# A change to a kernel

A Trainium2 kernel in Tile. Each change is traced through the code before it is run; then its result is given, and at the end why.

## The inputs

From the reference program:

~~~python
D_MODEL = 2048
BATCH = 1
SEQ = 512
DEPTH = 1
N_MIXERS = 2
GRID_W = 64
N_HEADS = 16
HEAD_DIM = D_MODEL // N_HEADS
WIN_H_MAX = 8
WIN_W = 16
CONV_WIDTH = 31
D_FF = 4 * D_MODEL
N_CONV_LAYERS = (DEPTH + N_MIXERS - 1) // N_MIXERS
N_NA_LAYERS = DEPTH // N_MIXERS
NORM_EPS = 1e-5
kernel_name = "hybrid_conformer_natten_encoder"
_drawn_inputs = setup_inputs
def setup_inputs(seed: int = 0) -> dict:
    key = jax.random.key(seed)
    ks = jax.random.split(key, 24)
    def nrm(k, shape, scale):
        return jax.random.normal(k, shape, jnp.float32) * scale
    d = D_MODEL
    return {
        "x": nrm(ks[0], (BATCH, SEQ, d), 1.0),
        "norm_mix_g": 1.0 + nrm(ks[1], (DEPTH, d), 0.02),
        "norm_ffn_g": 1.0 + nrm(ks[2], (DEPTH, d), 0.02),
        "final_norm_g": 1.0 + nrm(ks[3], (d,), 0.02),
        "conv_w_pw1": nrm(ks[4], (N_CONV_LAYERS, d, 2 * d), d ** -0.5),
        "conv_b_pw1": nrm(ks[5], (N_CONV_LAYERS, 2 * d), 0.02),
        "conv_w_dw": nrm(ks[6], (N_CONV_LAYERS, CONV_WIDTH, d), CONV_WIDTH ** -0.5),
        "conv_b_dw": nrm(ks[7], (N_CONV_LAYERS, d), 0.02),
        "conv_ln_g": 1.0 + nrm(ks[8], (N_CONV_LAYERS, d), 0.02),
        "conv_ln_b": nrm(ks[9], (N_CONV_LAYERS, d), 0.02),
        "conv_w_pw2": nrm(ks[10], (N_CONV_LAYERS, d, d), d ** -0.5),
        "conv_b_pw2": nrm(ks[11], (N_CONV_LAYERS, d), 0.02),
        "na_w_qkv": nrm(ks[12], (N_NA_LAYERS, d, 3 * d), d ** -0.5),
        "na_b_qkv": nrm(ks[13], (N_NA_LAYERS, 3 * d), 0.02),
        "na_rpb": nrm(ks[14], (N_NA_LAYERS, N_HEADS, 2 * WIN_H_MAX - 1, 2 * WIN_W - 1), 0.1),
        "na_w_o": nrm(ks[15], (N_NA_LAYERS, d, d), d ** -0.5),
        "na_b_o": nrm(ks[16], (N_NA_LAYERS, d), 0.02),
        "ffn_w_up": nrm(ks[17], (DEPTH, d, D_FF), d ** -0.5),
        "ffn_w_down": nrm(ks[18], (DEPTH, D_FF, d), D_FF ** -0.5),
    }
def setup_inputs(seed=0):
    import zlib
    import numpy as np
    out = dict(_drawn_inputs(seed))
    spreads = {}
    factors = {'norm_mix_g': 4.394,
     'norm_ffn_g': 3.32,
     'final_norm_g': 8.683,
     'conv_b_pw1': 4.394,
     'conv_ln_g': 4.199,
     'conv_ln_b': 4.88,
     'conv_b_pw2': 3.203,
     'conv_b_dw': 7.13}
    for name, (base, spread) in spreads.items():
        noise = np.random.default_rng([zlib.crc32(name.encode()), seed]).standard_normal(out[name].shape)
        drawn = base * np.exp(spread * noise) if base else spread * noise
        out[name] = __import__('jax').numpy.asarray(drawn.astype(out[name].dtype))
    for name, factor in factors.items():
        out[name] = (out[name] * factor).astype(out[name].dtype)
    return out
~~~

## The kernel

This version passes the check below.

~~~python
from contextlib import ExitStack
import concourse.bass as bass
import concourse.tile as tile
from concourse import mybir
from concourse.masks import make_identity
from concourse._compat import with_exitstack
F32 = mybir.dt.float32
F32R = mybir.dt.float32r
AF = mybir.ActivationFunctionType
ALU = mybir.AluOpType
PSUM = bass.MemoryType.PSUM
P = 128
T = 512
D = 2048
DFF = 8192
NK = D // P
CW = 31
HALF = CW // 2
UW = T + CW - 1
EPS = 1e-5
C_GMIX, C_GFFN, C_GFIN, C_BA, C_BG, C_BDW, C_LNG, C_LNB, C_BPW2 = (16 * i for i in range(9))
HT = T // 2
EDGE = HT + 16
WBUFS = 3
FORM_AT = {(0, 2): 6, (1, 0): 7}
FIRST_UNITS = [(u, p) for u in range(2) for p in range(3)] + [(0, 3), (1, 3)]
POOL_TAPS = [5, 5, 6, 5] * 3 + [6, 5, 9]
LAST_POOL, LAST_PE = (7, 7), (7, 12)
PE_TAPS = max(LAST_PE)
SHIFT_FROM = 2
WARM = 8
FIRST_POOL = 8
SUM_AT, SCALE_AT = (0, 15), (1, 13)
PE_AT = 4
SPLIT_AT = (1, 4)
NEXT_AT = 7
LN_AT = ((0, 1, 0), (0, 2, 0), (0, 2, 3))
LN_FIRST = (3, 6)
UNIT = 256
N_UNITS = DFF // UNIT
FIN_POOL = (4, 8), ()
@with_exitstack
def conformer_layer(ctx: ExitStack, tc: tile.TileContext, xT, vecs, wdw, w1, w2, wupb, wdn, outT):
    nc = tc.nc
    const = ctx.enter_context(tc.tile_pool(name="const", bufs=1))
    acts = ctx.enter_context(tc.tile_pool(name="acts", bufs=1))
    wpool = ctx.enter_context(tc.tile_pool(name="wpool", bufs=WBUFS))
    pp = ctx.enter_context(tc.tile_pool(name="pp", bufs=1, space=PSUM))
    ctx.enter_context(tc.manual_schedule(engines={mybir.EngineType.PE}))
    vec = const.tile([P, 144], F32, name="vec")
    ones = const.tile([P, P], F32, name="ones")
    nc.vector.memset(ones, 1.0)
    ident = const.tile([P, P], F32, name="ident")
    make_identity(nc, ident)
    tiny = const.tile([P, 1], F32, name="tiny")
    nc.scalar.activation(out=tiny, in_=ones[:, 0:1], func=AF.Sigmoid)
    invd = const.tile([P, 2], F32, name="invd")
    nc.vector.memset(invd[:, 0:1], 1.0 / D)
    nc.vector.memset(invd[:, 1:2], -1.0 / D)
    nmean = const.tile([P, P], F32, name="nmean")
    nc.vector.memset(nmean, -1.0 / P)
    mhalf = const.tile([P, 4], F32, name="mhalf")
    nc.vector.memset(mhalf, -0.5)
    slots = [acts.tile([P, 7, T], F32R, name=f"slot{i}") for i in range(5)]
    def hl(k):
        return tuple(slots[n // 7][:, n % 7, :] for n in (2 * k, 2 * k + 1))
    def col(base, k):
        return vec[:, base + k : base + k + 1]
    pieces = []
    w1v = w1.rearrange("(k p) (s c) -> p s k c", p=P, s=2)
    for k in range(0, NK, 2):
        pieces.append((w1v[:, :, k : k + 2, 0 : 2 * P], [P, 2, 2, 2 * P]))
    for j in range(2, NK):
        for k in range(0, NK, 4):
            pieces.append((w1v[:, :, k : k + 4, j * P : (j + 1) * P], [P, 2, 4, P]))
    n_p1 = len(pieces)
    def wide(w, r0, c0):
        pieces.append((w[r0 : r0 + 2 * P, c0 : c0 + 512].rearrange("(k p) c -> p k c", p=P), [P, 2, 512]))
    for g in range(4):
        for k in range(0, NK, 2):
            wide(w2, k * P, g * 512)
    BLOCKS = [P, 2, 4, P]
    piece_of = {}
    def up_piece(u, p):
        piece_of[u, p] = len(pieces)
        pieces.append((wupb[u, p], BLOCKS))
    def down_pieces(units):
        for g in range(4):
            for u in units:
                wide(wdn, u * UNIT, g * 512)
    jobs = [("up", FIRST_UNITS)]
    for u in range(2, N_UNITS):
        jobs.append(("up", [(u, p) for p in range(4)]))
        if u % 2 == 0 and 2 <= u < N_UNITS - 2:
            jobs.append(("down", (u - 2, u - 1)))
    jobs.append(("down", tuple(range(N_UNITS - 4, N_UNITS))))
    for kind, what in jobs:
        if kind == "up":
            for u, p in what:
                up_piece(u, p)
        else:
            down_pieces(what)
    raws, prepped = {}, {}
    state = {"raw": 0, "prep": 0}
    def fetch(upto):
        while state["raw"] < min(upto, len(pieces)):
            i = state["raw"]
            src, shape = pieces[i]
            r = wtile(i, "wr", F32)
            if i < n_p1:
                for s in range(2):
                    nc.sync.dma_start(out=r[:, s], in_=src[:, s])
            elif shape is BLOCKS:
                nc.sync.dma_start(out=r.rearrange("p a b c -> p (a b c)"), in_=src)
            else:
                nc.sync.dma_start(out=r, in_=src)
            raws[i] = r
            state["raw"] += 1
    def home(i, tag):
        if i == n_p1 and tag != "wr":
            return ph1, tag, 1
        if (i < n_p1 and i % 4 == 3) or i == n_p1 + 4:
            return ph1, tag + "4", 1
        return wpool, tag, WBUFS
    def wtile(i, tag, dtype, shape=None):
        pool, tag, bufs = home(i, tag)
        return pool.tile(shape or pieces[i][1], dtype, tag=tag, name=f"{tag}{i}", bufs=bufs)
    def split_hi(i):
        r = raws[i]
        if i == len(pieces) - 1:
            prepped[i] = slots[1][:, 0:2], slots[1][:, 2:4]
        else:
            prepped[i] = wtile(i, "wh", F32R), wtile(i, "wl", F32R)
        nc.scalar.copy(out=prepped[i][0], in_=r)
    def split_lo(i, eng):
        r = raws.pop(i)
        hi, lo = prepped[i]
        eng.tensor_tensor(out=lo, in0=r, in1=hi.bitcast(F32), op=ALU.subtract)
    def split_blocks(i):
        r = raws.pop(i)
        s = wpool.tile(BLOCKS, F32, tag="ws", name=f"ws{i}", bufs=2)
        hr, hs = (wpool.tile([P, 2, n, P], F32R, tag="wh", name=f"wh{i}_{n}", bufs=WBUFS) for n in (3, 4))
        lr, ls = (wpool.tile([P, 2, n, P], F32R, tag="wl", name=f"wl{i}_{n}", bufs=WBUFS) for n in (3, 4))
        prepped[i] = (hr, lr), (hs, ls)
        nc.scalar.copy(out=hr, in_=r[:, :, 1:4])
        nc.vector.tensor_tensor(
            out=s[:, :, 0:2], in0=r[:, :, 1:3], in1=r[:, :, 0:1].to_broadcast([P, 2, 2, P]), op=ALU.add
        )
        nc.vector.tensor_add(out=s[:, :, 2], in0=s[:, :, 0], in1=r[:, :, 2])
        nc.vector.tensor_add(out=s[:, :, 3], in0=s[:, :, 2], in1=r[:, :, 3])
        nc.vector.tensor_tensor(out=lr, in0=r[:, :, 1:4], in1=hr.bitcast(F32), op=ALU.subtract)
        nc.scalar.copy(out=hs, in_=s)
        nc.vector.tensor_tensor(out=ls, in0=s, in1=hs.bitcast(F32), op=ALU.subtract)
    def prep(upto):
        fetch(upto + 2)
        while state["prep"] < min(upto, len(pieces)):
            i = state["prep"]
            state["prep"] += 1
            if pieces[i][1] is BLOCKS:
                split_blocks(i)
                continue
            split_hi(i)
            split_lo(i, nc.gpsimd if FIRST_POOL <= i < n_p1 else nc.vector)
    def mm3(out, wh, wl, xh, xl, start, stop, **kw):
        nc.tensor.matmul(out, lhsT=wh, rhs=xh, start=start, stop=False, **kw)
        nc.tensor.matmul(out, lhsT=wh, rhs=xl, start=False, stop=False, **kw)
        nc.tensor.matmul(out, lhsT=wl, rhs=xh, start=False, stop=stop, **kw)
    banks_of = {"mm": 4, "x": 3, "y": 1}
    def bank(tag, name):
        return pp.tile([P, T], F32, tag=tag, name=name, bufs=banks_of[tag])
    def diag(r, name, pool):
        n = r.shape[1]
        tag, bufs = ("diag", 2) if pool is ph1 else ("z", 3)
        dg = pool.tile([P, 4, P], F32, tag=tag, name=f"dg_{name}", bufs=bufs)[:, 0:n]
        nc.vector.tensor_tensor(
            out=dg,
            in0=ident[:, None, :].to_broadcast([P, n, P]),
            in1=r[:, :, None].to_broadcast([P, n, P]),
            op=ALU.mult,
        )
        return dg
    def spread(dg, out, start=True):
        nc.tensor.matmul(
            out, lhsT=ones, rhs=dg.rearrange("p a b -> p (a b)"), start=start, stop=True, skip_group_check=True
        )
        return out
    def colsum(b, c0, parts, t0, n, first, last, neg=0):
        for i, part in enumerate(parts):
            for t in range(n):
                nc.tensor.matmul(
                    b[:, c0 + t : c0 + t + 1],
                    lhsT=part[:, t0 + t * P : t0 + (t + 1) * P],
                    rhs=invd[:, neg : neg + 1],
                    start=first and i == 0 and t == 0,
                    stop=last and i == len(parts) - 1,
                    skip_group_check=True,
                )
    def rms_scale(b, name, pool, n=4):
        ms = pool.tile([P, n], F32, tag=f"ms{n}", name=f"ms_{name}", bufs=2)
        nc.vector.tensor_scalar_add(out=ms, in0=b[:, 0:n], scalar1=EPS)
        r = pool.tile([P, n], F32, tag=f"rr{n}", name=f"rr_{name}", bufs=2)
        nc.gpsimd.tensor_tensor(out=r, in0=ms, in1=mhalf[:, 0:n], op=ALU.pow)
        return diag(r, name, pool)
    p1 = ExitStack()
    ph1 = p1.enter_context(tc.tile_pool(name="ph1", bufs=2, reuse_waits="tile"))
    warm = bank("y", "warm")
    for _ in range(WARM):
        nc.tensor.matmul(warm[:, 0:P], lhsT=ones, rhs=ones, start=True, stop=True)
    xg = [ph1.tile([P, 4, T], F32, tag=f"v{g}", name=f"x{g}", bufs=1) for g in range(4)]
    def load_x(k, n=1):
        nc.sync.dma_start(
            out=xg[k // 4][:, k % 4 : k % 4 + n, :],
            in_=xT[k * P : (k + n) * P].rearrange("(k p) t -> p k t", p=P),
        )
    nc.scalar.dma_start(out=vec, in_=vecs)
    for i in range(8):
        raws[i] = wtile(i, "wr", F32)
        prepped[i] = wtile(i, "wh", F32R), wtile(i, "wl", F32R)
        if i < 2:
            for kk in range(2):
                load_x(2 * i + kk)
                nc.sync.dma_start(out=raws[i][:, :, kk], in_=pieces[i][0][:, :, kk])
        else:
            for s in range(2):
                nc.sync.dma_start(out=raws[i][:, s], in_=pieces[i][0][:, s])
            load_x(2 * i, 2)
    state["raw"] = state["prep"] = 8
    wd = ph1.tile([P, NK, CW], F32, name="wd", bufs=1)
    nc.sync.dma_start(out=wd, in_=wdw)
    ubuf = [ph1.tile([P, UW], F32, tag=f"u{i}", name=f"u{i}", bufs=1) for i in range(3)]
    for u in ubuf:
        nc.gpsimd.memset(u[:, 0:HALF], 0.0)
        nc.gpsimd.memset(u[:, HALF + T : UW], 0.0)
    def x_of(k):
        return xg[k // 4][:, k % 4, :]
    def split_scaled(k, src, g):
        hi, lo = hl(k)
        nc.scalar.activation(out=hi, in_=src, func=AF.Copy, scale=g)
        nc.vector.scalar_tensor_tensor(
            out=lo, in0=src, scalar=g, in1=hi.bitcast(F32), op0=ALU.mult, op1=ALU.subtract
        )
        return hi, lo
    ah, al = [None] * NK, [None] * NK
    ssp = bank("x", "ssx")
    ss = ph1.tile([P, T], F32, tag="S", name="ss", bufs=1)
    sqx = {}
    def square_x(k):
        sqx[k] = ph1.tile([P, T], F32, tag=("sq", "vt")[len(sqx) % 2], name=f"sqx{k}")
        nc.scalar.activation(out=sqx[k], in_=x_of(k), func=AF.Square)
    def add_x(k):
        if k == 0:
            nc.vector.tensor_copy(out=ssp, in_=sqx[k])
        else:
            nc.vector.tensor_add(out=ss if k == NK - 1 else ssp, in0=sqx[k], in1=ssp)
    ordered = {mybir.EngineType.DVE, mybir.EngineType.Activation, mybir.EngineType.Pool}
    with tc.manual_schedule(engines=ordered):
        for k in range(NK):
            ah[k], al[k] = split_scaled(k, x_of(k), col(C_GMIX, k))
            i, kk = divmod(k, 2)
            if i < 2 or kk == 0:
                part = slice(kk, kk + 1 + (i > 1))
                r, (hi, lo) = raws[i][:, :, part], prepped[i]
                nc.scalar.copy(out=hi[:, :, part], in_=r)
                nc.vector.tensor_tensor(
                    out=lo[:, :, part], in0=r, in1=hi[:, :, part].bitcast(F32), op=ALU.subtract
                )
            square_x(k)
            if k:
                add_x(k - 1)
        add_x(NK - 1)
    for i in range(8):
        raws.pop(i)
    def pw1(j, t0=0, n=T, more=False, hooks=None):
        pa, pg = bank("mm", f"pa{j}_{t0}")[:, 0:n], bank("mm", f"pg{j}_{t0}")[:, 0:n]
        for k in range(0, NK, 4):
            i = 4 * j + k // 4
            prep(min(i + 4, n_p1))
            wh, wl = prepped[i] if more else prepped.pop(i)
            for kk in range(4):
                if hooks and k + kk in hooks:
                    hooks[k + kk]()
                xh, xl = ah[k + kk][:, t0 : t0 + n], al[k + kk][:, t0 : t0 + n]
                for s, b in ((0, pa), (1, pg)):
                    mm3(b, wh[:, s, kk], wl[:, s, kk], xh, xl, k + kk == 0, k + kk == NK - 1)
        return pa, pg
    def first_pairs(hooks):
        banks = [[bank("mm", f"p{a}{j}") for a in "ag"] for j in range(2)]
        steps = [(j, k) for k in range(12) for j in range(2)] + [(j, k) for j in range(2) for k in range(12, NK)]
        for j, k in steps:
            if k % 4 == 0 and k >= 4:
                prep(8 + k // 4 - (1 - j if k < 12 else 0))
            if (j, k) in hooks:
                hooks[j, k]()
            wh, wl = prepped[k // 2]
            c = slice(j * P, (j + 1) * P)
            for w, x, stop in ((wh, ah[k], False), (wh, al[k], False), (wl, ah[k], k == NK - 1)):
                for s in range(2):
                    nc.tensor.matmul(
                        banks[j][s], lhsT=w[:, s, k % 2, c], rhs=x, start=k == 0 and x is ah[k] and w is wh, stop=stop
                    )
        for i in range(8):
            prepped.pop(i)
        return banks
    vg = [None] * 4
    box = {}
    def glu(j, pa, pg, t0=0):
        n = pa.shape[1]
        r = box["rmix"][:, t0 : t0 + n]
        tg = ph1.tile([P, T], F32, tag="tg", name=f"tg{j}_{t0}", bufs=1)[:, 0:n]
        nc.vector.tensor_mul(out=tg, in0=pg, in1=r)
        nc.scalar.activation(out=tg, in_=tg, func=AF.Sigmoid, bias=col(C_BG, j))
        nc.vector.tensor_mul(out=pa, in0=pa, in1=r)
        nc.vector.scalar_tensor_tensor(
            out=ubuf[j % 3][:, HALF + t0 : HALF + t0 + n],
            in0=pa,
            scalar=col(C_BA, j),
            in1=tg,
            op0=ALU.add,
            op1=ALU.mult,
        )
    def conv_parts(j, npool, t0=0, n=T, npe=0):
        u = ubuf[j % 3][:, t0 : t0 + n + CW - 1]
        vt = ph1.tile([P, T], F32, tag="vt", name=f"vt{j}_{t0}")[:, 0:n]
        if t0 == 0:
            box["chain"] = [bank("x", f"acc{j}_{i}") for i in range(2)]
        chain = [b[:, t0 : t0 + n] for b in box["chain"]]
        end = CW - npe
        pc = []
        def on_pool(c):
            pm = ph1.tile([P, T], F32, tag="pm", name=f"pm{j}_{t0}_{c}", bufs=3)[:, 0:n]
            if c == 0:
                nc.scalar.activation(
                    out=pm, in_=u[:, 0:n], func=AF.Identity, scale=wd[:, j, 0:1], bias=col(C_BDW, j)
                )
                pc.append(pm)
                return
            nc.scalar.activation(out=pm, in_=u[:, c : c + n], func=AF.Copy, scale=wd[:, j, c : c + 1])
            pn = ph1.tile([P, T], F32, tag="pc", name=f"pc{j}_{t0}_{c}")[:, 0:n]
            nc.gpsimd.tensor_add(out=pn, in0=pc[-1], in1=pm)
            pc.append(pn)
        def on_vector(c):
            acc = chain[(c - npool) % 2]
            src = acc
            if c == npool and j >= SHIFT_FROM:
                src = box["kbs"] if t0 else box["kb"][:, 0:n]
            elif c < npool + 2:
                w = wd[:, j, c : c + 1]
                if n == T:
                    nc.scalar.activation(out=acc, in_=u[:, c : c + n], func=AF.Copy, scale=w)
                else:
                    nc.vector.tensor_scalar_mul(out=acc, in0=u[:, c : c + n], scalar1=w)
                return
            nc.vector.scalar_tensor_tensor(
                out=acc if c < end - 1 else vt,
                in0=u[:, c : c + n],
                scalar=wd[:, j, c : c + 1],
                in1=src,
                op0=ALU.mult,
                op1=ALU.add,
            )
        def join():
            nc.vector.tensor_add(out=vt, in0=vt, in1=chain[(end - npool) % 2])
        return on_pool, on_vector, join, vt, pc
    def conv(j, npool):
        on_pool, on_vector, join, vt, pc = conv_parts(j, npool)
        for c in range(npool):
            on_pool(c)
        on_vector(npool + 1)
        for c in (npool, *range(npool + 2, CW)):
            on_vector(c)
        join()
        if j % 4 == 0:
            vg[j // 4] = ph1.tile([P, 4, T], F32, tag=f"v{j // 4}", name=f"v{j // 4}", bufs=1)
        nc.gpsimd.tensor_add(out=vg[j // 4][:, j % 4], in0=vt, in1=pc[-1])
    def conv_pe(acce, t0, n, i0, i1, npe, start=True):
        u = ubuf[(NK - 1) % 3]
        for i in range(i0, i1):
            c = CW - 1 - i
            nc.tensor.matmul(
                acce[:, t0 : t0 + n],
                lhsT=box["dgw"][:, i],
                rhs=u[:, t0 + c : t0 + c + n],
                start=start and i == 0,
                stop=i == npe - 1,
                skip_group_check=True,
            )
    def shift():
        box["kb"] = bank("y", "kb")
        nc.tensor.matmul(box["kb"], lhsT=nmean, rhs=vg[0][:, 0, :], start=True, stop=True)
        box["kbs"] = ph1.tile([P, HT], F32, name="kbs", bufs=1)
        nc.scalar.copy(out=box["kbs"], in_=box["kb"][:, HT:T])
    def sums(j):
        v = vg[j // 4][:, j % 4, :]
        if j < SHIFT_FROM:
            nc.vector.tensor_add(out=v, in0=v, in1=box["kb"])
        sq = ph1.tile([P, T], F32, tag="sq", name=f"sq{j}")
        nc.scalar.activation(out=sq, in_=v, func=AF.Square)
        box[j] = (v, sq)
        if j == NK - 2:
            return
        if j == 0:
            box["S"] = ph1.tile([P, T], F32, tag="S", name="S", bufs=1)
            box["Q"] = ph1.tile([P, T], F32, tag="Q", name="Q", bufs=1)
            nc.gpsimd.tensor_copy(out=box["S"], in_=v)
            nc.gpsimd.tensor_copy(out=box["Q"], in_=sq)
        else:
            nc.gpsimd.tensor_add(out=box["S"], in0=box["S"], in1=v)
            nc.gpsimd.tensor_add(out=box["Q"], in0=box["Q"], in1=sq)
    def x_sum():
        with tc.high_priority():
            b = bank("x", "cs_mix")
            colsum(b, 0, [ss], 0, 4, True, True)
            box["dg"] = rms_scale(b, "mix", ph1)
    def x_scale():
        with tc.high_priority():
            box["rmix"] = ph1.tile([P, T], F32, name="rmix", bufs=1)
            nc.scalar.copy(out=box["rmix"], in_=spread(box["dg"], bank("x", "sp_mix")))
    held = first_pairs({SUM_AT: x_sum, SCALE_AT: x_scale})
    for j in range(2):
        glu(j, *held[j])
    conv(0, POOL_TAPS[0])
    for j in range(2, NK - 1):
        banks = pw1(j)
        glu(j, *banks)
        if j == 3:
            shift()
            for i in range(2):
                sums(i)
        if j >= 2:
            conv(j - 1, POOL_TAPS[j - 1])
            if j >= 3:
                sums(j - 1)
        if j == NK - 3:
            box["dgw"] = ph1.tile([P, PE_TAPS, P], F32, tag="xn", name="dgw", bufs=1)
            for i in range(PE_TAPS):
                c = CW - 1 - i
                nc.scalar.activation(out=box["dgw"][:, i], in_=ident, func=AF.Copy, scale=wd[:, NK - 1, c : c + 1])
    last = NK - 1
    halves = (slice(0, HT), slice(HT, T))
    banks_a = pw1(last, 0, EDGE, more=True)
    fetch(n_p1 + 5)
    state["prep"] = n_p1 + 5
    split_hi(n_p1)
    split_lo(n_p1, nc.vector)
    glu(last, *banks_a)
    conv(last - 1, POOL_TAPS[last - 1])
    sums(last - 1)
    banks_b = pw1(last, HT, HT)
    S, Q = box["S"], box["Q"]
    sqlast = ph1.tile([P, T], F32, tag="sq", name="sqlast")
    vlast = vg[last // 4][:, last % 4]
    mus = ph1.tile([P, T], F32, name="mus", bufs=1)
    sh, sl = zip(*(hl(k) for k in range(NK)))
    st = [{}, {}]
    def ln_sums(h):
        t0, b = HT * h, stat[h]
        colsum(b, 0, [S, box[last - 1][0]], t0, 2, True, False, 1)
        colsum(b, 2, [Q, box[last - 1][1]], t0, 2, False, False)
    def ln_last(h):
        t0, b = HT * h, stat[h]
        colsum(b, 0, [vlast], t0, 2, False, True, 1)
        colsum(b, 2, [sqlast], t0, 2, False, True)
    def ln_square(h):
        nc.scalar.activation(out=sqlast[:, halves[h]], in_=vlast[:, halves[h]], func=AF.Square)
    def ln_diag_mean(h):
        st[h]["dm"] = diag(stat[h][:, 0:2], f"mu{h}", ph1)
    def ln_mean(h):
        b = rstd[:, 0:HT]
        spread(st[h]["dm"], b)
        nc.scalar.copy(out=mus[:, halves[h]], in_=b)
    def ln_m2(h):
        st[h]["m2"] = ph1.tile([P, 2], F32, name=f"m2{h}", bufs=1)
        nc.scalar.activation(out=st[h]["m2"], in_=stat[h][:, 0:2], func=AF.Square)
    def ln_var(h):
        st[h]["var"] = ph1.tile([P, 2], F32, name=f"var{h}", bufs=1)
        nc.vector.tensor_sub(out=st[h]["var"], in0=stat[h][:, 2:4], in1=st[h]["m2"])
    def ln_guard(h):
        v = st[h]["var"]
        nc.vector.tensor_scalar(out=v, in0=v, scalar1=0.0, scalar2=EPS, op0=ALU.max, op1=ALU.add)
    def ln_power(h):
        st[h]["r"] = ph1.tile([P, 2], F32, name=f"lnr{h}", bufs=1)
        nc.gpsimd.tensor_tensor(out=st[h]["r"], in0=st[h]["var"], in1=mhalf[:, 0:2], op=ALU.pow)
    def ln_diag_scale(h):
        st[h]["dr"] = diag(st[h]["r"], f"lnr{h}", ph1)
    def ln_scale(h):
        spread(st[h]["dr"], scale_of[h], h == 1)
    tmp = {}
    def ln_a(k, h):
        t = ph1.tile([P, HT], F32, tag="lt", name=f"lt{k}_{h}", bufs=4)
        nc.gpsimd.tensor_add(out=t, in0=vg[k // 4][:, k % 4, halves[h]], in1=mus[:, halves[h]])
        tmp["t", k, h] = t
    def ln_b(k, h):
        t = tmp["t", k, h]
        nc.vector.tensor_mul(out=t, in0=t, in1=scale_of[h])
        s = ph1.tile([P, HT], F32, tag="ls", name=f"ls{k}_{h}")
        nc.scalar.activation(out=s, in_=t, func=AF.Silu, scale=col(C_LNG, k), bias=col(C_LNB, k))
        nc.scalar.copy(out=sh[k][:, halves[h]], in_=s)
        tmp["s", k, h] = s
    def ln_c(k, h):
        nc.vector.tensor_sub(
            out=sl[k][:, halves[h]], in0=tmp["s", k, h], in1=sh[k][:, halves[h]].bitcast(F32)
        )
    def ln(k):
        t = ph1.tile([P, T], F32, tag="pc", name=f"lt{k}")
        nc.gpsimd.tensor_add(out=t, in0=vg[k // 4][:, k % 4], in1=mus)
        t2 = ph1.tile([P, T], F32, tag="vt", name=f"lu{k}")
        for h in range(2):
            nc.vector.tensor_mul(out=t2[:, halves[h]], in0=t[:, halves[h]], in1=scale_of[h])
        s = ph1.tile([P, T], F32, tag="pm", name=f"ls{k}", bufs=3)
        nc.scalar.activation(out=s, in_=t2, func=AF.Silu, scale=col(C_LNG, k), bias=col(C_LNB, k))
        nc.scalar.copy(out=sh[k], in_=s)
        nc.vector.tensor_sub(out=sl[k], in0=s, in1=sh[k].bitcast(F32))
    def ln_step(k, h, n=8):
        if k + 2 < n:
            ln_a(k + 2, h)
        ln_b(k, h)
    def second_steps(k0, k1):
        for k in range(k0, k1):
            some_pool(1 + (k < 3))
            ln_step(k, 0)
            some(1 + (k < 3))
            if k > 2:
                ln_c(k - 1, 0)
            if k == LN_FIRST[0]:
                split_lo(n_p1 + 2, nc.vector)
            if k == 3:
                split_hi(n_p1 + 3)
    with tc.manual_schedule(engines=ordered):
        acc0 = bank("mm", "acce0")
        npool, npe = LAST_POOL[0], LAST_PE[0]
        on_pool, on_vector, join, vt, pc = conv_parts(last, npool, 0, HT, npe)
        for c in range(npool):
            on_pool(c)
            if c in SPLIT_AT:
                split_hi(n_p1 + 1 + SPLIT_AT.index(c))
        conv_pe(acc0, 0, HT, 0, npe, npe)
        cols, rstd = bank("y", "cols"), bank("x", "acce1")
        stat, scale_of = (cols, rstd), (cols[:, HT:T], rstd[:, HT:T])
        ln_sums(0)
        for c in range(npool, CW - npe):
            on_vector(c)
        join()
        v = vlast[:, halves[0]]
        nc.vector.tensor_add(out=v, in0=pc[-1], in1=acc0[:, halves[0]])
        nc.vector.tensor_add(out=v, in0=v, in1=vt)
        ln_square(0)
        ln_last(0)
        glu(last, *(b[:, EDGE - HT : HT] for b in banks_b), EDGE)
        npool1, npe1 = LAST_POOL[1], LAST_PE[1]
        on_pool1, on_vector1, join1, vt1, pc1 = conv_parts(last, npool1, HT, HT, npe1)
        taps, pool_taps = list(range(npool1, CW - npe1)), list(range(npool1))
        def some(n, on=on_vector1, of=taps):
            for _ in range(n):
                if of:
                    on(of.pop(0))
        def some_pool(n):
            some(n, on_pool1, pool_taps)
        ln_m2(0)
        ln_diag_mean(0)
        ln_var(0)
        ln_guard(0)
        ln_power(0)
        nc.scalar.activation(out=tiny, in_=ones[:, 0:1], func=AF.Silu)
        ln_mean(0)
        some(2)
        ln_diag_scale(0)
        ln_scale(0)
        conv_pe(rstd, HT, HT, 0, PE_AT, npe1, False)
        ln_a(0, 0)
        ln_a(1, 0)
        some_pool(2)
        some(1)
        ln_step(0, 0)
        ln_step(1, 0)
        some(1)
        ln_c(0, 0)
        some_pool(2)
        some(1)
        ln_c(1, 0)
        split_lo(n_p1 + 1, nc.vector)
        second_steps(2, LN_FIRST[0])
    def second_taps():
        conv_pe(rstd, HT, HT, PE_AT, npe1, npe1, False)
        ln_sums(1)
        with tc.manual_schedule(engines=ordered):
            second_steps(*LN_FIRST)
            some_pool(99)
            some(99)
            ln_c(LN_FIRST[1] - 1, 0)
            join1()
            v = vlast[:, halves[1]]
            nc.vector.tensor_add(out=v, in0=pc1[-1], in1=rstd[:, halves[1]])
            nc.vector.tensor_add(out=v, in0=v, in1=vt1)
            ln_square(1)
    def second_sums():
        ln_last(1)
        with tc.manual_schedule(engines=ordered):
            ln_step(LN_FIRST[1], 0)
            split_lo(n_p1 + 3, nc.vector)
            ln_m2(1)
            ln_diag_mean(1)
            ln_var(1)
            ln_guard(1)
            ln_power(1)
            ln_c(LN_FIRST[1], 0)
            ln_step(LN_FIRST[1] + 1, 0)
            ln_diag_scale(1)
            ln_c(LN_FIRST[1] + 1, 0)
    def second_scale():
        ln_mean(1)
        ln_scale(1)
        with tc.manual_schedule(engines=ordered):
            ln_a(0, 1)
            for k in range(8):
                if k < 7:
                    ln_a(k + 1, 1)
                ln_b(k, 1)
                if k:
                    ln_c(k - 1, 1)
                if k == NEXT_AT:
                    split_hi(n_p1 + 4)
                    split_lo(n_p1 + 4, nc.gpsimd)
            ln_c(7, 1)
        for k in range(8, NK):
            ln(k)
        p1.close()
    ng = {"n": 0}
    pi = {"i": n_p1}
    def group(nk, rows_hi, rows_lo, hooks=None, split=0):
        n = ng["n"]
        ng["n"] += 1
        banks = box["banks"] = [bank("mm" if n % 2 == 0 else "xxxy"[m], f"g{n}_{m}") for m in range(4)]
        i0 = pi["i"]
        pi["i"] += nk // 2
        spans = [(h * HT, HT, p) for h in range(2) for p in range(split)]
        spans += [(0, T, p) for p in range(split, nk // 2)]
        for t0, w, p in spans:
            prep(i0 + p + 3 if t0 or w == T else min(i0 + p + 3, i0 + split))
            wh, wl = prepped[i0 + p]
            tok = slice(t0, t0 + w)
            order = [(kk, m) for kk in range(2) for m in range(4)]
            if w < T:
                order = [(kk, m) for m in range(4) for kk in range(2)]
            for kk, m in order:
                if hooks and kk == 0 and (t0, p, m) in hooks:
                    hooks[t0, p, m]()
                k = 2 * p + kk
                c = slice(m * P, (m + 1) * P)
                mm3(
                    banks[m][:, tok],
                    wh[:, kk, c],
                    wl[:, kk, c],
                    rows_hi[k][:, tok],
                    rows_lo[k][:, tok],
                    k == 0 and t0 == 0,
                    k == nk - 1,
                    skip_group_check=split > 0,
                )
        return banks
    OF_RAW = ((3, 3, 0), (6, 0, 0), (4, 1, 0))
    OF_SUM = ((0, 3, 1), (2, 2, 1), (1, 1, 1), (5, 2, 0))
    T4_OF, blocks_of = [], {}
    def pair_operand(kt):
        if kt < 3:
            return ph2.tile([P, 7, 2, HT], F32R, tag=f"T{kt}", name=f"T{kt}", bufs=1)
        return slots[kt - 3].rearrange("p a (h t) -> p a h t", h=2)
    def form(kt, b):
        t1, t2, t3, t4, b11, b12, b21, b22 = (b[:, i] for i in range(8))
        nc.vector.tensor_sub(out=t3, in0=b12, in1=b22)
        nc.vector.tensor_sub(out=t1, in0=b22, in1=b21)
        nc.vector.scalar_tensor_tensor(out=t2, in0=t3, scalar=-1.0, in1=b21, op0=ALU.mult, op1=ALU.subtract)
        nc.vector.tensor_add(out=t4, in0=t2, in1=b11)
    def place(kt, b):
        o = pair_operand(kt)
        nc.scalar.copy(out=o[:, :, 0], in_=b[:, 0:7])
        nc.vector.tensor_tensor(out=o[:, :, 1], in0=b[:, 0:7], in1=o[:, :, 0].bitcast(F32), op=ALU.subtract)
        assert len(T4_OF) == kt
        T4_OF.append(o)
    hT = []
    Q2 = None
    for g in range(4):
        hooks = {}
        if g == 0:
            hooks = dict(zip(LN_AT, (second_taps, second_sums, second_scale)))
        if g == 3:
            hooks = {(0, 2 + 2 * i, 0): (lambda kt: lambda: place(kt, blocks_of[kt]))(3 + i) for i in range(3)}
        banks = group(NK, sh, sl, hooks, split=4 if g == 0 else 0)
        if g == 0:
            ph2 = ctx.enter_context(tc.tile_pool(name="ph2", bufs=2, reuse_waits="tile"))
            for i in range(4):
                t = ph2.tile([P, 4, T], F32, tag=f"h{i}", name=f"h{i}", bufs=1)
                nc.sync.dma_start(out=t, in_=xT[i * 4 * P : (i + 1) * 4 * P].rearrange("(k p) t -> p k t", p=P))
                hT.append(t)
            Q2 = ph2.tile([P, T], F32, tag="Q2", name="Q2", bufs=1)
        for m in range(4):
            k = 4 * g + m
            h = hT[g][:, m, :]
            nc.vector.scalar_tensor_tensor(
                out=h, in0=banks[m], scalar=col(C_BPW2, k), in1=h, op0=ALU.add, op1=ALU.add
            )
            if m % 2 == 0:
                blocks = ph2.tile([P, 8, HT], F32, tag="z", name=f"blocks{k // 2}", bufs=3)
            at = 4 + m % 2 * 2
            nc.scalar.activation(
                out=blocks[:, at : at + 2].rearrange("p a b -> p (a b)"), in_=h, func=AF.Copy, scale=col(C_GFFN, k)
            )
            sq = ph2.tile([P, T], F32, tag="W", name=f"sqh{k}", bufs=1)
            nc.scalar.activation(out=sq, in_=h, func=AF.Square)
            if k == 0:
                nc.gpsimd.tensor_copy(out=Q2, in_=sq)
            else:
                nc.gpsimd.tensor_add(out=Q2, in0=Q2, in1=sq)
            if m % 2:
                blocks_of[k // 2] = blocks
                if g < 3:
                    form(k // 2, blocks)
                if k // 2 < 3:
                    place(k // 2, blocks)
    def ffn_sum(b):
        colsum(b, 0, [Q2], 0, 4, False, True)
        box["dg"] = rms_scale(b, "ffn", ph2)
    def ffn_scale():
        r2 = box["r2"] = ph2.tile([P, T], F32, tag="Q2", name="r2", bufs=1)
        nc.scalar.copy(out=r2, in_=spread(box["dg"], bank("mm", "sp_ffn")))
    z_of = {}
    unit_banks = {}
    def up(parts):
        for u, p in parts:
            if u not in unit_banks:
                n = ng["n"]
                ng["n"] += 1
                unit_banks[u] = [bank("mm" if n % 2 == 0 else "xxxy"[m], f"u{u}_{m}") for m in range(4)]
            banks = unit_banks[u]
            i = pi["i"]
            pi["i"] += 1
            assert i == piece_of[u, p]
            prep(i + 2)
            if len(T4_OF) < 8 and (u, p) in FORM_AT:
                kt = FORM_AT[u, p]
                form(kt, blocks_of[kt])
                place(kt, blocks_of[kt])
            if (u, p) == FIRST_UNITS[-2]:
                ffn_sum(unit_banks[1][0][:, HT:T])
            for (wh, wl), of in zip(prepped.pop(i), (OF_RAW, OF_SUM)):
                for kk in range(2):
                    kt = 2 * p + kk
                    for b, (x, q, half) in enumerate(of):
                        out = banks[q][:, half * HT : half * HT + HT]
                        xh, xl = T4_OF[kt][:, x, 0], T4_OF[kt][:, x, 1]
                        first = kt == 0 and (of is OF_RAW or (q, half) == (2, 1))
                        mm3(out, wh[:, kk, b], wl[:, kk, b], xh, xl, first, kt == 7, skip_group_check=True)
                if (u, p) == FIRST_UNITS[-1] and of is OF_RAW:
                    ffn_scale()
                    activate(0, box["c0"])
            if p == 3:
                c = combine(u, unit_banks.pop(u))
                if u:
                    activate(u, c)
                else:
                    box["c0"] = c
    def combine(u, banks):
        def two(b):
            return b.rearrange("p (a t) -> p a t", a=2)
        c = ph2.tile([P, 6, HT], F32, tag="W", name=f"c{u}", bufs=1)
        q1 = c[:, 0]
        def bc(a):
            return a[:, None, :].to_broadcast([P, 2, HT])
        nc.scalar.copy(out=q1, in_=banks[0][:, 0:HT])
        nc.vector.tensor_tensor(out=c[:, 2:6:2], in0=two(banks[1]), in1=bc(q1), op=ALU.add)
        nc.vector.tensor_tensor(out=c[:, 3:6:2], in0=two(banks[2]), in1=bc(c[:, 4]), op=ALU.add)
        nc.vector.tensor_tensor(out=c[:, 0:2], in0=two(banks[3]), in1=bc(c[:, 5]), op=ALU.subtract)
        nc.vector.tensor_sub(out=c[:, 3], in0=c[:, 3], in1=banks[3][:, HT:T])
        return c
    def activate(u, c):
        t = c[:, 0:4].rearrange("p (m a) t -> p m (a t)", m=2)
        nc.vector.scalar_tensor_tensor(
            out=t, in0=t, scalar=0.0, in1=box["r2"][:, None, :].to_broadcast([P, 2, T]), op0=ALU.max, op1=ALU.mult
        )
        nc.scalar.activation(out=t, in_=t, func=AF.Square)
        if u == N_UNITS - 1:
            zh, zl = slots[0][:, 0:2], slots[0][:, 2:4]
        else:
            z = ph2.tile([P, 2, 2, T], F32R, tag="z", name=f"z{u}", bufs=3)
            zh, zl = z[:, 0], z[:, 1]
        nc.scalar.copy(out=zh, in_=t)
        nc.vector.tensor_sub(out=zl, in0=t, in1=zh.bitcast(F32))
        z_of[u] = [(zh[:, m], zl[:, m]) for m in range(2)]
    Q3 = None
    for kind, what in jobs[:-1]:
        if kind == "up":
            up(what)
            continue
        zh, zl = zip(*(t for u in what for t in z_of[u]))
        for g in range(4):
            banks = group(2 * len(what), zh, zl)
            for m in range(4):
                h = hT[g][:, m, :]
                nc.vector.tensor_add(out=h, in0=h, in1=banks[m])
    last_units = jobs[-1][1]
    zh, zl = zip(*(t for u in last_units for t in z_of[u]))
    kc = len(zh)
    Q3 = ph2.tile([P, T], F32, tag="Q2", name="Q3", bufs=1)
    sqo = [ph2.tile([P, 7, T], F32, tag=f"T{i}", name=f"sqo{i}", bufs=1) for i in range(3)]
    def sq_of(k):
        return sqo[k // 7][:, k % 7, :]
    for g in range(3):
        banks = group(kc, zh, zl)
        for m in range(4):
            k = 4 * g + m
            h = hT[g][:, m, :]
            nc.vector.tensor_add(out=h, in0=h, in1=banks[m])
            sq = sq_of(k)
            nc.scalar.activation(out=sq, in_=h, func=AF.Square)
            nc.scalar.activation(out=h, in_=h, func=AF.Copy, scale=col(C_GFIN, k))
            if k == 0:
                nc.vector.tensor_copy(out=Q3, in_=sq)
            else:
                nc.vector.tensor_add(out=Q3, in0=Q3, in1=sq)
    sqs = [sq_of(12 + m) for m in range(4)]
    def finish(t0):
        tok = slice(t0, t0 + HT)
        with tc.manual_schedule(engines=ordered):
            for m in range(4):
                h = hT[3][:, m, tok]
                nc.vector.tensor_add(out=h, in0=h, in1=box["banks"][m][:, tok])
                nc.scalar.activation(out=sqs[m][:, tok], in_=h, func=AF.Square)
                if t0 == 0 and m:
                    nc.vector.tensor_add(out=Q3[:, tok], in0=Q3[:, tok], in1=sqs[m - 1][:, tok])
            if t0 == 0:
                nc.vector.tensor_add(out=Q3[:, tok], in0=Q3[:, tok], in1=sqs[3][:, tok])
            for m in range(4):
                h = hT[3][:, m, tok]
                nc.scalar.activation(out=h, in_=h, func=AF.Copy, scale=col(C_GFIN, 12 + m))
    def fin_sum(t0=0):
        if t0 == 0:
            b = bank("mm", "cs_fin0")
            colsum(b, 0, [Q3], t0, 2, True, True)
        else:
            b = box["csb"]
            colsum(b, 0, sqs, t0, 2, False, True)
        with tc.manual_schedule(engines=ordered):
            box["dg"] = rms_scale(b, f"fin{t0}", ph2, 2)
    def fin_head():
        box["csb"] = bank("mm", "cs_finb")
        colsum(box["csb"], 0, [Q3], HT, 2, True, False)
    def fin_scale(t0=0):
        tok = slice(t0, t0 + HT)
        rf = spread(box["dg"], bank("mm", f"sp_fin{t0}")[:, 0:HT])
        rfs = ph2.tile([P, T], F32, tag="W", name=f"rfs{t0}", bufs=1)[:, 0:HT]
        with tc.manual_schedule(engines=ordered):
            if FIN_POOL[t0 > 0]:
                nc.scalar.copy(out=rfs, in_=rf)
            for i, (g, m, n) in enumerate(fin_parts):
                h2 = hT[g][:, m : m + n, tok]
                if i in FIN_POOL[t0 > 0]:
                    nc.gpsimd.tensor_mul(out=h2, in0=h2, in1=rfs[:, None, :].to_broadcast([P, n, HT]))
                else:
                    nc.vector.tensor_mul(out=h2, in0=h2, in1=rf[:, None, :].to_broadcast([P, n, HT]))
        for g, m, n in fin_parts:
            k = 4 * g + m
            nc.sync.dma_start(
                out=outT[k * P : (k + n) * P, tok].rearrange("(k p) t -> p k t", p=P),
                in_=hT[g][:, m : m + n, tok],
            )
    fin_parts = [(0, 0, 1), (0, 1, 1)] + [(i // 2, i % 2 * 2, 2) for i in range(1, 8)]
    group(
        kc,
        zh,
        zl,
        {(HT, 0, 0): lambda: finish(0), (HT, 0, 3): fin_sum, (HT, 1, 2): fin_scale, (HT, 3, 0): fin_head},
        split=kc // 2,
    )
    finish(HT)
    fin_sum(HT)
    fin_scale(HT)
def kernel(**inputs):
    import numpy as np
    import concourse.bacc as bacc
    from concourse.bass_utils import run_bass_kernel_spmd
    a = {k: np.asarray(v) for k, v in inputs.items()}
    def cols(v):
        return v.reshape(-1, P).T
    def blocks(w):
        w = w.reshape(4, 2, 2, P, N_UNITS, 2, P)
        w = np.stack([w[:, :, 1, :, :, 0], w[:, :, 0, :, :, 0], w[:, :, 1, :, :, 1], w[:, :, 0, :, :, 1]], axis=4)
        return np.ascontiguousarray(w.transpose(3, 0, 2, 1, 4, 5)).reshape(N_UNITS, 4, P, 8 * P)
    arrays = {
        "xT": np.ascontiguousarray(a["x"][0].T),
        "vecs": np.ascontiguousarray(
            np.concatenate(
                [
                    cols(a["norm_mix_g"][0]),
                    cols(a["norm_ffn_g"][0]),
                    cols(a["final_norm_g"]),
                    cols(a["conv_b_pw1"][0]),
                    cols(a["conv_b_dw"][0]),
                    cols(a["conv_ln_g"][0]),
                    cols(a["conv_ln_b"][0]),
                    cols(a["conv_b_pw2"][0]),
                ],
                axis=1,
            )
        ),
        "wdw": np.ascontiguousarray(a["conv_w_dw"][0].reshape(CW, NK, P).transpose(2, 1, 0)),
        "w1": np.ascontiguousarray(a["conv_w_pw1"][0]),
        "w2": np.ascontiguousarray(a["conv_w_pw2"][0]),
        "wupb": blocks(a["ffn_w_up"][0]),
        "wdn": np.ascontiguousarray(a["ffn_w_down"][0]),
    }
    nc = bacc.Bacc("TRN2", target_bir_lowering=False, num_devices=1, dynamic_dma_scratch_size=1024)
    args = [
        nc.dram_tensor(n, v.shape, mybir.dt.from_np(v.dtype), kind="ExternalInput").ap() for n, v in arrays.items()
    ]
    out = nc.dram_tensor("outT", (D, T), F32, kind="ExternalOutput").ap()
    with tile.TileContext(nc, schedule_with_timeline_sim=True) as tc:
        conformer_layer(tc, *args, out)
    r = run_bass_kernel_spmd(nc, [arrays], core_ids=[0])
    return np.ascontiguousarray(r.results[0]["outT"].T)[None]
~~~

## The check

Each version is built for the chip and then run in the instruction-level simulator with its race detector on. The run must end, and the outputs must be finite and agree with the reference within bounds. A version can fail by a data race, a semaphore race, a deadlock, NaN or inf, wrong values, a read of memory that it has not written, or a refusal by the build. The simulator fills memory that was never written with NaN and refuses most reads of bytes that still belong to an earlier tile. Tile gives a tile its slot at its first write; tiles of one tag take their slots in the order in which the code first writes them, while other ready work may be reordered; a deadlock over slots is found when the kernel is built. The race detector takes semaphore waits and drains, with what follows from them, as order. Queue order serves between TensorE's matmuls and transposes, except in the row-tile case below; on another engine it does not order a compute instruction's write after an earlier compute instruction's read, whatever the distance. It also counts as data races, when nothing orders them, two engines on one PSUM bank and 32-partition quadrant, reads included; two matmuls from different row tiles of one tiling mode into one bank and quadrant; and two Pool instructions in which different Q7 cores both read or both write the same 16 partitions, the cores being counted from each operand's start partition. A wait on an engine's compute instruction covers its earlier compute instructions. Most reads of SBUF or PSUM bytes last written under another tensor's name are refused, padding included.

## Change 1, to the kernel above

~~~diff
--- before.py
+++ after.py
@@ -38,7 +38,7 @@
 LN_FIRST = (3, 6)
 UNIT = 256
 N_UNITS = DFF // UNIT
-FIN_POOL = (4, 8), ()
+FIN_POOL, FIN_CUT = (4, 8), 5
 @with_exitstack
 def conformer_layer(ctx: ExitStack, tc: tile.TileContext, xT, vecs, wdw, w1, w2, wupb, wdn, outT):
     nc = tc.nc
@@ -626,13 +626,14 @@
         p1.close()
     ng = {"n": 0}
     pi = {"i": n_p1}
-    def group(nk, rows_hi, rows_lo, hooks=None, split=0):
+    def group(nk, rows_hi, rows_lo, hooks=None, split=0, cuts=None):
         n = ng["n"]
         ng["n"] += 1
+        cuts = cuts or ((0, HT), (HT, HT))
         banks = box["banks"] = [bank("mm" if n % 2 == 0 else "xxxy"[m], f"g{n}_{m}") for m in range(4)]
         i0 = pi["i"]
         pi["i"] += nk // 2
-        spans = [(h * HT, HT, p) for h in range(2) for p in range(split)]
+        spans = [(t0, w, p) for t0, w in cuts for p in range(split)]
         spans += [(0, T, p) for p in range(split, nk // 2)]
         for t0, w, p in spans:
             prep(i0 + p + 3 if t0 or w == T else min(i0 + p + 3, i0 + split))
@@ -817,62 +818,93 @@
             else:
                 nc.vector.tensor_add(out=Q3, in0=Q3, in1=sq)
     sqs = [sq_of(12 + m) for m in range(4)]
-    def finish(t0):
-        tok = slice(t0, t0 + HT)
+    cuts = (0, HT), (HT, P), (HT + P, P)
+    def finish(i):
+        t0, n = cuts[i]
+        tok = slice(t0, t0 + n)
         with tc.manual_schedule(engines=ordered):
             for m in range(4):
                 h = hT[3][:, m, tok]
                 nc.vector.tensor_add(out=h, in0=h, in1=box["banks"][m][:, tok])
                 nc.scalar.activation(out=sqs[m][:, tok], in_=h, func=AF.Square)
-                if t0 == 0 and m:
+                if i == 0 and m:
                     nc.vector.tensor_add(out=Q3[:, tok], in0=Q3[:, tok], in1=sqs[m - 1][:, tok])
-            if t0 == 0:
+            if i == 0:
                 nc.vector.tensor_add(out=Q3[:, tok], in0=Q3[:, tok], in1=sqs[3][:, tok])
             for m in range(4):
                 h = hT[3][:, m, tok]
                 nc.scalar.activation(out=h, in_=h, func=AF.Copy, scale=col(C_GFIN, 12 + m))
-    def fin_sum(t0=0):
-        if t0 == 0:
+    def fin_head():
+        box["csb"] = bank("mm", "cs_finb")
+        colsum(box["csb"], 0, [Q3], HT, 2, True, False)
+    def fin_sum(i):
+        t0, n = cuts[i]
+        if i == 0:
             b = bank("mm", "cs_fin0")
             colsum(b, 0, [Q3], t0, 2, True, True)
         else:
-            b = box["csb"]
-            colsum(b, 0, sqs, t0, 2, False, True)
+            b = box["csb"][:, i - 1 : i]
+            colsum(b, 0, sqs, t0, 1, False, True)
         with tc.manual_schedule(engines=ordered):
-            box["dg"] = rms_scale(b, f"fin{t0}", ph2, 2)
-    def fin_head():
-        box["csb"] = bank("mm", "cs_finb")
-        colsum(box["csb"], 0, [Q3], HT, 2, True, False)
-    def fin_scale(t0=0):
-        tok = slice(t0, t0 + HT)
-        rf = spread(box["dg"], bank("mm", f"sp_fin{t0}")[:, 0:HT])
-        rfs = ph2.tile([P, T], F32, tag="W", name=f"rfs{t0}", bufs=1)[:, 0:HT]
+            box["dg"] = rms_scale(b, f"fin{i}", ph2, n // P)
+    def fin_spread(i):
+        n = cuts[i][1]
+        box["rf"] = spread(box["dg"], bank("mm", f"sp_fin{i}")[:, 0:n])
+        if i == 0:
+            box["rfs"] = ph2.tile([P, T], F32, tag="W", name="rfs", bufs=1)[:, 0:n]
+            with tc.manual_schedule(engines=ordered):
+                nc.scalar.copy(out=box["rfs"], in_=box["rf"])
+    def fin_scale(i, some):
+        t0, w = cuts[i]
+        tok = slice(t0, t0 + w)
         with tc.manual_schedule(engines=ordered):
-            if FIN_POOL[t0 > 0]:
-                nc.scalar.copy(out=rfs, in_=rf)
-            for i, (g, m, n) in enumerate(fin_parts):
+            for j in some:
+                g, m, n = fin_parts[j]
                 h2 = hT[g][:, m : m + n, tok]
-                if i in FIN_POOL[t0 > 0]:
-                    nc.gpsimd.tensor_mul(out=h2, in0=h2, in1=rfs[:, None, :].to_broadcast([P, n, HT]))
+                if i == 0 and j in FIN_POOL:
+                    nc.gpsimd.tensor_mul(out=h2, in0=h2, in1=box["rfs"][:, None, :].to_broadcast([P, n, w]))
                 else:
-                    nc.vector.tensor_mul(out=h2, in0=h2, in1=rf[:, None, :].to_broadcast([P, n, HT]))
-        for g, m, n in fin_parts:
+                    nc.vector.tensor_mul(out=h2, in0=h2, in1=box["rf"][:, None, :].to_broadcast([P, n, w]))
+        for j in some:
+            g, m, n = fin_parts[j]
             k = 4 * g + m
             nc.sync.dma_start(
                 out=outT[k * P : (k + n) * P, tok].rearrange("(k p) t -> p k t", p=P),
                 in_=hT[g][:, m : m + n, tok],
             )
     fin_parts = [(0, 0, 1), (0, 1, 1)] + [(i // 2, i % 2 * 2, 2) for i in range(1, 8)]
+    early, late = range(FIN_CUT), range(FIN_CUT, len(fin_parts))
+    def first_scale():
+        fin_spread(0)
+        fin_scale(0, early)
+    def second_finish():
+        finish(1)
+        fin_scale(0, late)
+    def second_scale_up():
+        fin_spread(1)
+        fin_scale(1, early)
+    t1, t2 = HT, HT + P
     group(
         kc,
         zh,
         zl,
-        {(HT, 0, 0): lambda: finish(0), (HT, 0, 3): fin_sum, (HT, 1, 2): fin_scale, (HT, 3, 0): fin_head},
+        {
+            (t1, 0, 0): lambda: finish(0),
+            (t1, 1, 1): lambda: fin_sum(0),
+            (t1, 2, 3): first_scale,
+            (t1, 3, 1): fin_head,
+            (t2, 0, 0): second_finish,
+            (t2, 1, 3): lambda: fin_sum(1),
+            (t2, 3, 2): second_scale_up,
+        },
         split=kc // 2,
+        cuts=cuts,
     )
-    finish(HT)
-    fin_sum(HT)
-    fin_scale(HT)
+    finish(2)
+    fin_scale(1, late)
+    fin_sum(2)
+    fin_spread(2)
+    fin_scale(2, range(len(fin_parts)))
 def kernel(**inputs):
     import numpy as np
     import concourse.bacc as bacc
~~~

### Trace

1. The diff, hunk by hunk.
 - `FIN_POOL, FIN_CUT = (4, 8), 5`: constants only.
 - `group(..., cuts=None)`: spans come from `cuts`, default two halves. It touches the group's four banks, pieces `prepped[i0 + p]` and the rows `zh`, `zl`.
 - `finish(i)`: token ranges (0,256), (256,128), (384,128); banks, `hT[3]`, `sqs`, `Q3`.
 - `fin_sum(i)`: bank `cs_finb` columns 0 and 1, and new tags `ms1`, `rr1` through `rms_scale(..., n // P)`. Its `diag` uses tag `z`.
 - `fin_spread`, `fin_scale`: banks `sp_fin0..2`, tag `W`, output DMAs.
 - The hook table and the tail calls are moved.

2. Which group is the last, and on which banks? Group numbers: 4 for the second pointwise product, 32 units, 14 mid `down` jobs × 4 = 56, then 4 last: 96 in all. The last has n = 95, odd, so its tags are `"xxxy"[m]`. The `mm` banks then serve `cs_fin0`, `sp_fin0`, `cs_finb`, `sp_fin1`, `sp_fin2`: five tiles on four slots. `sp_fin2` takes the slot of `cs_fin0`, last read by `rms_scale` much earlier. No cycle there.

3. Does the third cut accumulate properly? `last_units` is range(28, 32), so `kc` = 8, `split` = 4, and there are 12 spans. `start` is `k == 0 and t0 == 0`. By the Trainium skill's PSUM page the first matmul clears the written-bits of the whole 2 KiB bank, so columns 256..383 and 384..511 are overwritten at k = 0 and added to afterwards. For t0 = 256 and 384, k = 0 comes first for each m. Values hold.

4. Are the weights kept for three passes? `prepped[i0 + p]` is not popped. Pieces 0 to 2 of the group sit in the three `wh`/`wl` slots and the fourth in `slots[1]` by `if i == len(pieces) - 1`. No later piece asks for a slot. Closed.

5. Shapes for n = 1. `b = box["csb"][:, i - 1 : i]`, then `colsum(b, 0, sqs, t0, 1, False, True)` writes column 0 of that slice, tokens 256..383 for i = 1 and 384..511 for i = 2. `fin_head` has put the `Q3` part into columns 0 and 1, with start True on column 0's matmul alone. `rms_scale` forms [P,1], `diag` gives [P,1,P], and `spread` writes [P,128] into `[:, 0:n]`. All agree.

6. Space, since `ms1` and `rr1` are added, 2 buffers each, 32 B padded: 128 B.
 - const: 576 + 512 + 512 + 32 + 32 + 512 + 32 = 2208.
 - acts: 5 × 14336 = 71680.
 - wpool: 9 × 4096 + 2 × 4096 = 45056.
 - ph2: 3 × 14336 + 4 × 8192 + 2048 + 3 × 8192 + 6144 + 8 × 32 + 128 = 108928.
 The total is 227872, against roughly 229376 − 1024 = 228352. It fits with a few hundred bytes to spare, if the scratch argument counts bytes per partition.

7. Which slots does the `z` tag have when `fin_sum(0)` runs? In `diag`: `tag, bufs = ("diag", 2) if pool is ph1 else ("z", 3)`. The call passes `ph2`, so `dg_fin0` is a `z` tile, with 3 slots. The other users are `z = ph2.tile([P, 2, 2, T], F32R, tag="z", name=f"z{u}", bufs=3)` for every unit but u = 31, which goes to `slots[0]`. The last group's rows come from units 28, 29, 30 and 31. Hence z28, z29 and z30 fill all three slots, and `dg_fin0`, next in the order of first writes, must have the slot of one of them.

8. When does a slot come free? `rows_hi[k][:, tok]` with k = 2p + kk: z28 serves p = 0, z29 p = 1, z30 p = 2, in every cut. With cuts (0,256), (256,128), (384,128) the last reads of z28 are the matmuls of span (384, 0), m = 3; z29's are in (384, 1), z30's in (384, 2). A tile's release depends on all its accessors, so the earlier spans free nothing.

9. What must run on TensorE before that? TensorE is under `tc.manual_schedule(engines={mybir.EngineType.PE})`, so it follows program order:
 - (256, 0): hook `finish(0)`, matmuls.
 - (256, 1, 1): `fin_sum(0)`: `colsum` on PE, then the add on VectorE, the power on Pool, and `diag` on VectorE writing `dg_fin0`.
 - (256, 2, 3): `first_scale`, where `fin_spread(0)` issues `spread(box["dg"], ...)`, a matmul that reads `dg_fin0`.
 - (256, 3), then (384, 0, 0..3): the last reads of z28.
 So the spread waits for `dg_fin0`, `dg_fin0` waits for the slot of z28, and z28's release waits for matmuls that stand after the spread on the same engine. That is a cycle.

10. Can any of its edges be absent? Could the spread be moved later? The PE order is manual. Could `dg_fin0` take another slot? All three hold tiles with reads in the 384 cut. Could z28 be released by column range? `reuse_waits="tile"` is a pool option whose code is not printed. Whatever waits it places, `dg_fin0` covers bytes 0..1023 of the slot. z28's `zh` rows for m = 0 start there, with tokens 0..255, yet the release is per tile over all accessors. The slot is handed over only when the tile is released, so a partial overlap does not help.

11. Did the old table meet the same thing? Its cuts were two, `fin_sum` was at (256, 0, 3) and `fin_scale` at (256, 1, 2). z28's last reads were in (256, 0, 3), before the spread in PE order. The wait could be met there, just barely. The new third cut puts z28's last reads behind the spread, so the old placement's margin is gone.

12. Remaining places, briefly. `box["rf"]` still names `sp_fin0` in `second_finish`, because `fin_spread(1)` comes later. `rfs` is written by the ScalarE copy before Pool's reads at j = 4 and 8. The bank reads in `finish(1)` against the 384-cut matmuls are serialized by bank, and no cycle arises from them alone.

13. Weighing: arithmetic, banks and space hold. The slot cycle over tag `z` is present on every schedule, since both the PE order and the tile's reads are fixed, and it is met when slots are given out during the build. The forecast is a deadlock: `dg_fin0` is never given a slot, so `sp_fin0`'s matmul can never be issued.

Verdict before the run: it deadlocks (chance of passing: 4 in 100).

### Result

The version deadlocked.

~~~text
DeadlockException: Deadlock detected!
Tile dg_fin0_16937 (needed by I-16938, InstTensorTensor from kernel.py::175) is waiting for a slot of tag 'z' of pool 'ph2' (bufs=3); all of that tag's slots are held by z28_15352, z29_15871, z30_16110.
If the tiles on a line above must be live at the same time, raise bufs= for their tag or give some of them another tag.
  line 947, in kernel: with tile.TileContext(nc, schedule_with_timeline_sim=True) as tc:
~~~

## Trying a fix

Steps 7 to 9 found this fault: `dg_fin0`, written by the `diag` multiply (line 175), needs one of three `z` slots held by `z28`, `z29` and `z30`, whose last reads in the 384 cut stand behind its own spread on TensorE. It needs a slot outside `z`; `ws` is idle after unit 31.

~~~diff
--- before.py
+++ after.py
@@ -171,5 +171,5 @@
     def diag(r, name, pool):
         n = r.shape[1]
-        tag, bufs = ("diag", 2) if pool is ph1 else ("z", 3)
+        tag, bufs = ("diag", 2) if pool is ph1 else ("ws", 2) if pool is wpool else ("z", 3)
         dg = pool.tile([P, 4, P], F32, tag=tag, name=f"dg_{name}", bufs=bufs)[:, 0:n]
         nc.vector.tensor_tensor(
@@ -196,10 +196,10 @@
                     skip_group_check=True,
                 )
-    def rms_scale(b, name, pool, n=4):
+    def rms_scale(b, name, pool, n=4, dpool=None):
         ms = pool.tile([P, n], F32, tag=f"ms{n}", name=f"ms_{name}", bufs=2)
         nc.vector.tensor_scalar_add(out=ms, in0=b[:, 0:n], scalar1=EPS)
         r = pool.tile([P, n], F32, tag=f"rr{n}", name=f"rr_{name}", bufs=2)
         nc.gpsimd.tensor_tensor(out=r, in0=ms, in1=mhalf[:, 0:n], op=ALU.pow)
-        return diag(r, name, pool)
+        return diag(r, name, pool if dpool is None else dpool)
     p1 = ExitStack()
     ph1 = p1.enter_context(tc.tile_pool(name="ph1", bufs=2, reuse_waits="tile"))
@@ -847,5 +847,5 @@
             colsum(b, 0, sqs, t0, 1, False, True)
         with tc.manual_schedule(engines=ordered):
-            box["dg"] = rms_scale(b, f"fin{i}", ph2, n // P)
+            box["dg"] = rms_scale(b, f"fin{i}", ph2, n // P, wpool)
     def fin_spread(i):
         n = cuts[i][1]
~~~

All three final diagonals move to the two `ws` slots, free once unit 31 is prepared. `dg_fin2` can reuse the slot of `dg_fin0`, whose spread comes earlier. A diagonal takes 2048 of the slot's 4096 bytes, so no space is added, and the ffn diagonal stays on `z`. The remaining risk is a bank or ordering fault in the three-cut tail that the deadlock hid; the printed order shows none, so a pass is likely. Chance of passing: 88 in 100.

The patched version passed the check.

The run confirms that the slot cycle is gone and that the three-cut tail holds in the simulator; the patched version was not run on a chip. The patch cures the fault and keeps all of the change. It gives up only a third buffer: the final diagonals now rotate over two `ws` slots. The printed code shows no other place to mend, since the ffn diagonal is formed before the last group's rows.

## Why change 1 failed

The rule is that a tile gets its slot at its first write and, when all of the tag's slots are held, only from a tile whose accessors can all be issued and finish earlier. Its first half comes from the check's printed statement about first writes, the second is step 8's, with TensorE held in program order by `tc.manual_schedule`.

In the kernel before the change, the last reads of z28 were in (256, 0), and the spread stood at (256, 1, 2), so the release could come first.

On a chip. The build stops while the instructions are being ordered, so no program exists and nothing reaches a chip.

The trace in hindsight. The forecast was right and by the true cause: steps 8 and 9, and the slot holders named in step 7, hold and decide the case. Step 7's list of the other users of tag `z` is incomplete: the `blocks` tiles, the ffn diagonal `dg_ffn` and the later diagonals `dg_fin1` and `dg_fin2` take it too. The `blocks` tiles and `dg_ffn` are first written and last read before the last group, and `dg_fin1` and `dg_fin2` are first written after `dg_fin0`, so they hold no slot when `dg_fin0` asks for one.

Step 10 has one false number: "`dg_fin0` covers bytes 0..1023 of the slot". The tile is [P, 4, P] in F32, 2048 bytes; only the written slice of two blocks is 1024. The conclusion does not depend on it. That step also named `reuse_waits="tile"`, whose code is not printed, but argued for any waits that it places.

The counts of steps 2, 3 and 6 hold on recount: 96 groups, n = 95, 12 spans, 227872 bytes. The patched version keeps the same pools and tags, so its run settles step 6's doubt on space, and steps 3, 5 and 12 on sums and banks.

To carry over. When a change cuts a matmul group into more passes, find the new last read of each operand tile, and check that no later tile of the same tag that can only take its slot must be first written for an instruction that stands before that last read in a manual order.
